# A change to a kernel

A Trainium2 kernel in raw Bass. Each change is traced through the code before it is run; then its result is given, and at the end why.

## The inputs

From the reference program:

~~~python
D_MODEL = 1024
BATCH = 1
SEQ = 512
DEPTH = 4
DEC_BATCH = 8
DEC_SEQ = 1
PAST_LEN = 4096
PAGE_SIZE = 128
N_MIXERS = 3
N_SCONV_LAYERS = (DEPTH + 2) // 3
N_RWKV_LAYERS = (DEPTH + 1) // 3
N_GLA_LAYERS = DEPTH // 3
CONV_W = 3
RMS_EPS = 1e-6
N_MOD = 6
RWKV_HEAD = 64
RWKV_HEADS = D_MODEL // RWKV_HEAD
RWKV_DECAY_LORA = 64
RWKV_A_LORA = 64
RWKV_GATE_LORA = 128
RWKV_GN_EPS = 64e-5
GLA_HEADS = 4
GLA_DK_TOTAL = D_MODEL // 2
GLA_DV_TOTAL = D_MODEL
GLA_DK = GLA_DK_TOTAL // GLA_HEADS
GLA_DV = GLA_DV_TOTAL // GLA_HEADS
GLA_GATE_RANK = 16
GLA_GATE_NORMALIZER = 16.0
GLA_CHUNK = 64
D_FF = ((8 * D_MODEL // 3 + 127) // 128) * 128
kernel_name = 'hybrid_sconv_rwkv7_gla_convffn_adaln_step'
~~~

The reference program's inputs, by name, type and shape:

~~~text
x_prompt: float32 [1, 512, 1024]
x_sample: float32 [8, 1, 1024]
state_conv_a: float32 [2, 8, 2, 1024]
state_shift_b: float32 [1, 8, 1024]
state_wkv_b: float32 [1, 8, 16, 64, 64]
state_gla_c: float32 [1, 8, 4, 128, 256]
state_conv_ffn: float32 [4, 8, 2, 2816]
c_prompt: float32 [1, 1024]
c_sample: float32 [8, 1024]
ada_w: float32 [4, 1024, 6144]
ada_b: float32 [4, 6144]
norm_g: float32 [4, 4, 1024]
sconv_w_in: float32 [2, 1024, 3072]
sconv_conv_w: float32 [2, 3, 1024]
sconv_w_out: float32 [2, 1024, 1024]
rwkv_mu: float32 [1, 6, 1024]
rwkv_w_rkv: float32 [1, 3, 1024, 1024]
rwkv_w0: float32 [1, 1024]
rwkv_w1: float32 [1, 1024, 64]
rwkv_w2: float32 [1, 64, 1024]
rwkv_a0: float32 [1, 1024]
rwkv_a1: float32 [1, 1024, 64]
rwkv_a2: float32 [1, 64, 1024]
rwkv_g1: float32 [1, 1024, 128]
rwkv_g2: float32 [1, 128, 1024]
rwkv_k_k: float32 [1, 1024]
rwkv_k_a: float32 [1, 1024]
rwkv_r_k: float32 [1, 16, 64]
rwkv_lnx_w: float32 [1, 1024]
rwkv_lnx_b: float32 [1, 1024]
rwkv_w_o: float32 [1, 1024, 1024]
gla_w_in: float32 [1, 1024, 3072]
gla_wa1: float32 [1, 1024, 16]
gla_wa2: float32 [1, 16, 512]
gla_ba: float32 [1, 512]
gla_onorm_g: float32 [1, 256]
gla_w_o: float32 [1, 1024, 1024]
ffn_w_up: float32 [4, 1024, 5632]
ffn_conv_w: float32 [4, 3, 2816]
ffn_conv_b: float32 [4, 2816]
ffn_w_down: float32 [4, 2816, 1024]
~~~

## The kernel

This version passes the check below. Parts that the changes do not touch are left out, as marked.

~~~python
import math
from contextlib import ExitStack
import concourse.bass as bass
from concourse import mybir
F32 = mybir.dt.float32
F32R = mybir.dt.float32r
ALU = mybir.AluOpType
ACT = mybir.ActivationFunctionType
AX = mybir.AxisListType
P = 128
D = 1024
TP = 512
# ... lines 13 to 15 left out
KT = D // P
DFF = 2816
FT = DFF // P
NSEQ = 1 + NS
MODT = 6 * KT
GT = 3 * KT
# ... lines 22 to 30 left out
GH = 4
# ... lines 32 to 38 left out
TG = T // NG
SPAN = 3 * TG
# ... lines 41 to 46 stand in the diff
ADA_G = GT // KT
VEC_STEP = 3
# ... lines 49 to 54 left out
def trunk_kernel(nc, A, O, depth):
    ctx = ExitStack()
    with ctx:
        cursor = [(nc.sbuf_base + 63) // 64 * 64]
        def at(name, shape, dt, offset):
            return nc.alloc_sbuf_tensor_at(name, shape, dt, offset=offset)
# ... lines 61 to 71 left out
        proj = at("proj", [P, KT, T], F32, u_off)
        big_off = cursor[0]
# ... lines 74 to 80 left out
        ada_raw = sb("ada_raw", [P, 2, ADA_W])
# ... lines 82 to 203 left out
        shift_rows = at("shift_rows", [NSEQ, D], F32, big_off + 3 * slab_bytes)
        shift_in = at("shift_in", [NS, D], F32, half_off)
        ahead_at = {0: [big_off + 62400 + i * 4 * ADA_W for i in range(6)],
                    2: [big_off + 3 * slab_bytes + 8192 + i * 4 * ADA_W for i in range(6)],
                    "down": [u_off + slab_bytes + i * 4 * ADA_W for i in range(4)]
# ... lines 209 to 214 stand in the diff
        g_so = prod[:, 0, 0:GDV]
        g_sqs = prod[:, 1, 0:KT * NS]
        vec_rows = at("vec_rows", [P, 7, P], F32, big_off)
        x_rows = at("x_rows", [P, 4, D], F32, big_off + 4096)
        xs_rows = at("xs_rows", [NS, D], F32, big_off + 4096 + 16384)
        c_rows = at("c_rows", [NSEQ, D], F32, big_off + 8192 + 16384)
# ... lines 221 to 224 left out
        banks = ctx.enter_context(nc.psum_tensor("banks", [P, 8 * 512], F32))
        bank = [banks[:, i * 512:(i + 1) * 512] for i in range(8)]
        tile_ps = [(bank[0], bank[1]), (bank[2], bank[3])]
# ... lines 228 to 230 left out
        rstd_ps = (bank[5][:, 0:TP], bank[7][:, P:P + NS])
        def sem(name):
            return ctx.enter_context(nc.semaphore(name))
# ... lines 234 to 243 left out
        tile_free = [sem(f"tile_free{i}") for i in range(2)]
# ... lines 245 to 251 stand in the diff
        st_loaded = [sem(f"st_loaded{i}") for i in range(2)]
# ... lines 253 to 268 left out
        rstd_ready, rstd_turned = sem("rstd_ready"), sem("rstd_turned")
# ... lines 270 to 276 stand in the diff
        y_right = sem("y_right")
        y_sample_out = sem("y_sample_out")
        outs_done = sem("outs_done")
        dve_step = sem("dve_step")
# ... lines 281 to 321 left out
        wkv_copied, wkv_out_done = sem("wkv_copied"), sem("wkv_out_done")
# ... lines 323 to 325 left out
        rk_ready, bonus_mm, g_mm, gated, yhi_done, xy_ready = (sem("rk_ready"), sem("bonus_mm"), sem("g_mm"),
# ... lines 327 to 370 left out
        post = 0
        pre = 0
        for l in range(depth):
# ... lines 374 to 386 left out
            phase("out", l, KT // 2, 2, 2, 0, 0, pre=pre,
                  x=((hid_hi, hid_lo, hid_ready, count["unit"] - KT), (u_hi, u_lo, xy_ready, 0),
                     (go_hi, go_lo, xy_ready, KT))[mixer],
                  proj=proj if hid_x else proj_b)
# ... lines 391 to 399 left out
        NBLK, NUNIT = count["blk"], count["unit"]
# ... lines 401 to 410 left out
        HALVES = 2 * depth
        def in_norms(h):
            return 2 <= h < HALVES
# ... lines 414 to 422 stand in the diff
            i = 4 + 2 * (k % 2)
            return bank[i], bank[i + 1]
        def ada_group(p):
            return p["ada"] // GT
        block = ctx.enter_context(nc.Block())
        @block.sync
        def _(sp):
# ... lines 430 to 437 left out
            def ada_columns(h, i):
                src = A["ada_w"][h // 2].rearrange("(k p) c -> p k c", p=P)
                c0 = (h % 2) * GT * P + i // KT * ADA_W
                return src[:, i % KT, c0:c0 + ADA_W]
            def load_ada_pair(h, pair):
                for s in range(2):
                    i = 2 * pair + s
                    a = h * GT + i
                    sp.wait_ge(ada_used, a + 1 - KT if h == 1 else a + 1 if pair > 7 else a - 5)
                    sp.dma_start(ada_raw[:, s, :], ada_columns(h, i)).then_inc(ada_loaded[s], 16)
            def load_ada_slot(p, slot):
                if pair_of(p, slot) is not None:
                    load_ada_pair(p["ada"] // GT, pair_of(p, slot))
            def load_ahead(h, i, first=0):
                sp.dma_start(ahead_of(h)[i][:, :], ada_columns(h, first + i)).then_inc(ada_pro_loaded[i], 16)
            def load_again(h):
                for i in range(6):
# ... lines 455 to 465 stand in the diff
            w = A["ada_w"][0].rearrange("(k p) c -> p k c", p=P)
            for i in range(PRO_STEPS):
                sp.dma_start(ada_pro[i % len(ada_pro)][:, :, :], w[:, :, i * PRO_T * P:(i + 1) * PRO_T * P])\
                  .then_inc(ada_pro_loaded[i], 16)
            sp.wait_ge(st_zeroed, 1)
            for p in plan:
                l, n0, q0, a0 = p["l"], p["blk"], p["unit"], p["ada"]
                j = l // 3
                if p["kind"] == "sconv":
                    w = A["sconv_w_in"][j].rearrange("(k p) c -> p k c", p=P)
                    st = A["state_conv_a"][j].rearrange("b r c -> (b r) c")
                    for it in range(p["iters"]):
                        for e in range(2):
                            m = 2 * it + e
                            q_par = e
                            load_state(q0 + m, st[:, ds(m * P, P)])
# ... lines 482 to 487 stand in the diff
                                    load_ada_slot(p, 3 * it + k // 2)
# ... lines 489 to 525 left out
                elif p["kind"] == "gla":
# ... lines 527 to 531 left out
                    for half in range(2):
                        hs = slice(half * NS * GH // 2, (half + 1) * NS * GH // 2)
                        sp.dma_start(g_sS[:, hs, :], st[:, hs, :]).then_inc(side_loaded, 16)
                elif p["kind"] == "rwkv":
# ... lines 536 to 540 left out
                    for hh in range(2):
                        sp.dma_start(O["wkv_b_prompt"][0, 0].rearrange("(j a) v k -> a v j k", a=2)[hh],
                                     wkv_out[hh * HD:(hh + 1) * HD, :, :]).then_inc(wkv_out_done, 16)
                elif p["kind"] == "out":
                    w = {0: A["sconv_w_out"][j], 1: A["rwkv_w_o"][j % 1], 2: A["gla_w_o"][j % 1]}[l % 3]
                    w = w.rearrange("(k p) c -> p k c", p=P)
# ... lines 547 to 559 stand in the diff
                        st = O["gla_c_sample"][0].rearrange("b h k v -> k (b h) v")
                        sp.wait_ge(gs_ready, NS // 2)
                        for half in range(2):
                            hs = slice(half * NS * GH // 2, (half + 1) * NS * GH // 2)
                            sp.dma_start(st[:, hs, :], g_sS[:, hs, :]).then_inc(gs_out, 16)
# ... lines 565 to 605 left out
            if depth > 1:
                sp.wait_ge(s_state_out, 32)
                sp.wait_ge(shift_out, 32)
                sp.wait_ge(wkv_out_done, 32)
# ... lines 610 to 624 left out
        def _(pool):
# ... lines 626 to 653 left out
            for hh in range(2):
# ... lines 655 to 657 left out
                pstep(pool.affine_select(out=head_ident[rs, :], in_=head_ident[rs, :], compare_op=ALU.not_equal, fill=1.0,
                                         base=0, pattern=[[-1, HD]], channel_multiplier=1))
# ... lines 660 to 671 left out
            def low(n, s):
                pool.wait_ge(hi_done, n + 1)
                pool.tensor_tensor(w_lo[:, s, :, :], w_raw[:, s, :, :], w_hi[:, s, :, :].bitcast(F32),
                                   ALU.subtract).then_inc(lo_done, 1)
            def low_parts(n, s):
                pool.wait_ge(hi_done, n + 1)
                for k in range(0, KT, 2):
                    ins = pool.tensor_tensor(w_lo[:, s, k:k + 2, :], w_raw[:, s, k:k + 2, :],
                                             w_hi[:, s, k:k + 2, :].bitcast(F32), ALU.subtract)
                ins.then_inc(lo_done, 1)
# ... lines 682 to 685 left out
                pool.tensor_tensor(tail[:, e, 2:2 + NS], gate[:, e, TP + 4:GW:3], ones[:, 0:NS], ALU.mult).then_inc(tail_copied, 1)
            low_parts(0, 0)
# ... lines 688 to 694 stand in the diff
                        n, k = n0 + 6 * it + 3 * e, 3 * e
                        low(n + 2, k % 2)
                        low(n + 3, (k + 1) % 2)
                        tails(q0 + 2 * it + e, e, gate_ready)
                        if ahead:
                            low(n + 4, k % 2)
# ... lines 701 to 703 left out
                    conv_tile(p["iters"] - 1, 0, True)
                    conv_tile(p["iters"] - 1, 1, False)
# ... lines 706 to 772 left out
                elif p["kind"] == "rwkv":
                    def first_inverse(w, q, g):
# ... lines 775 to 781 left out
                        pool.tensor_tensor(inv, inv, idb, ALU.add).then_inc(inv_ready, 1)
# ... lines 783 to 807 left out
                    with pool.Fori(0, NCH - 1) as c:
                        scan_step(2 * c + 1, 1)
                        scan_step(2 * c + 2, 0)
                    scan_step(2 * NCH - 1, 1, False)
# ... lines 812 to 820 stand in the diff
                elif p["kind"] == "out":
                    with pool.Fori(0, p["iters"]) as it:
                        for e in range(2):
                            low(n0 + 2 * it + e + 1, (e + 1) % 2)
                elif p["kind"] == "up":
                    def hidden_tile(it, e, ahead):
# ... lines 827 to 833 left out
                    hidden_tile(p["iters"] - 1, 0, True)
                    hidden_tile(p["iters"] - 1, 1, False)
# ... lines 836 to 845 left out
        def _(act):
# ... lines 847 to 859 left out
            def high(n, s):
                act.wait_ge(w_loaded[s], 16 * half_of(n) + 16)
                act.wait_ge(block_done, n + 1)
                act.activation(w_hi[:, s, :, :], w_raw[:, s, :, :], ACT.Copy).then_inc(hi_done, 1)
# ... lines 864 to 874 left out
                act.dma_start(sample, rows[2:2 + NS, e, :]).then_inc(rows_out[e], 16)
# ... lines 876 to 884 stand in the diff
                    if in_norms(half) and k == 1:
                        copy_sums(ADA_G * (half - 1))
                act.wait_ge(sq_used, KT * (i + 1))
                root()
# ... lines 889 to 892 left out
            statistics(0, 0)
            half_of = lambda n: 0
            high(0, 0)
            def copy_sums(group):
                late = 0 if group >= ADA_G else KT
# ... lines 898 to 906 stand in the diff
                if pair is not None and pair % (KT // 2) == KT // 2 - 1:
                    copy_sums((p["ada"] - GT) // KT + pair // (KT // 2))
            def square_last(s, n, index):
                act.wait_ge(sum_ready, index + 1)
                act.wait_ge(block_done, n + 3)
                act.activation(csb[:, 1, 0:HALF], tile_ps[s][0][:, 0:HALF], ACT.Square)
                act.activation(csb[:, 1, HALF:T], tile_ps[s][1][:, 0:HALF], ACT.Square).then_inc(last_squared, 1)
            def evacuate(t_half, s, n, dst):
                act.wait_ge(block_done, n + 3)
                act.activation(dst[:, 0:HALF], tile_ps[s][0][:, 0:HALF], ACT.Copy)
                return act.activation(dst[:, HALF:T], tile_ps[s][1][:, 0:HALF], ACT.Copy)
            for p in plan:
                l, n0, q0, t0 = p["l"], p["blk"], p["unit"], p["tile"]
                last = p["last"]
# ... lines 921 to 927 stand in the diff
                                act.wait_ge(scaled, s + 1)
                                act.activation(dw_hi[:, s, :, :], w_raw[:, s, :, :], ACT.Copy).then_inc(hi_done, 1)
                    else:
                        half_of = lambda _n: n0 // 2
                        high(n0 + 1, 1)
# ... lines 933 to 951 left out
                elif p["kind"] == "post":
                    act.wait_ge(ss_done, p["post"] + 1)
                    root()
                    if n0 < NBLK:
                        half_of = lambda _n: n0 // 2
                        high(n0 + 1, 1)
                elif p["kind"] == "sconv":
                    j = l // 3
                    def conv_tile(it, e, ahead):
# ... lines 961 to 967 left out
                        for i in range(2, 4 + ahead):
                            half_of = lambda _n, i=i: n0 // 2 + 3 * it + (k + i) // 2
# ... lines 970 to 979 left out
                        conv_tile(it, 1, it < p["iters"] - 1)
                elif p["kind"] == "rproj":
# ... lines 982 to 999 left out
                    def rank_tile(s, dst):
                        act.wait_ge(block_done, n0 + 2 + s + 3)
                        act.activation(dst[:, 0:HALF], tile_ps[s][0][:, 0:HALF], ACT.Copy)
                        act.activation(dst[:, HALF:T], tile_ps[s][1][:, 0:HALF], ACT.Copy).then_inc(tile_free[s], 2)
# ... lines 1004 to 1007 left out
                    half_of = lambda _n: n0 // 2 + 2
# ... lines 1009 to 1066 left out
                    for i, dst_slab in enumerate((rw_r, rw_k, rw_v)):
# ... lines 1068 to 1070 left out
                        for b in range(KT):
                            n, e = nb + b, b % 2
                            if not (i == 2 and b == KT - 1 or i == 0 and b == 0):
                                half_of = lambda _n: (n + 1) // 2
# ... lines 1075 to 1086 left out
                elif p["kind"] == "gproj":
# ... lines 1088 to 1092 left out
                    half_of = lambda _n: n0 // 2
                    gate_rank(n0, 0)
                    half_of = lambda _n: n0 // 2 + 1
# ... lines 1096 to 1134 left out
                    for b in range(2, 2 + GT):
                        n, j = n0 + b, b - 2
                        if b < GT + 1:
                            half_of = lambda _n: (n + 1) // 2
# ... lines 1139 to 1162 left out
                elif p["kind"] == "gla":
# ... lines 1164 to 1168 left out
                    half_of = lambda _n: n0 // 2
# ... lines 1170 to 1196 left out
                elif p["kind"] == "rwkv":
                    def exponents(c, q):
                        src, b = rw_G[:, 4 * q:4 * q + 4, ds(HD * c, HD)], bd[q]
                        act.activation(b["Ep"][:, :, 1:HD + 1], src, ACT.Exp)
                        act.activation(b["Em"][:, :, :], src, ACT.Exp, scale=-1.0).then_inc(exp_done, 1)
# ... lines 1202 to 1217 left out
                    def scores_out(w, q, n):
                        j, hh = n // 2, n % 2
                        pair, b, rs = slice(2 * j, 2 * j + 2), bank[4 + (n + 1) % 4], slice((1 - hh) * HD, (2 - hh) * HD)
# ... lines 1221 to 1253 left out
                    def scan_step(c, q, one_more, two_more):
                        w = 2 * c + q
                        for lvl in range(1, NLV):
# ... lines 1257 to 1265 left out
                            else:
                                for k in ((0, 1, 2), (3, 4, 5), (6, 7))[lvl - 1]:
                                    ins = act.activation(bonus_ones[:, k, :], pair_ones[:, :], ACT.Copy,
                                                         scale=vec("rwkv_r_k", k))
# ... lines 1270 to 1308 left out
                        act.activation(gn_tmp[:, k % 2, :], rw_y[:, k, :], ACT.Square).then_inc(csq_done, 1)
# ... lines 1310 to 1321 stand in the diff
                        for e in range(2):
                            n = n0 + 2 * it + e
                            nonlocal half_of
                            half_of = lambda _n, e=e: n0 // 2 + it + (e + 1) // 2
                            high(n + 1, (e + 1) % 2)
                            if final and e:
# ... lines 1328 to 1337 stand in the diff
                    def hidden_tile(it, e, ahead):
                        nonlocal half_of
# ... lines 1340 to 1350 left out
                        half_of = lambda _n: n0 // 2 + 2 * it + e + 1
# ... lines 1352 to 1363 left out
                    hidden_tile(p["iters"] - 1, 0, True)
                    hidden_tile(p["iters"] - 1, 1, False)
                elif p["kind"] == "down":
                    act.activation(warm[:, :], eps_col[:, :], ACT.Sqrt)
                    def down(it, final):
                        for e in range(2):
                            for i in range(3):
                                k = 3 * e + i
                                nonlocal half_of
                                half_of = lambda _n, k=k: n0 // 2 + 3 * it + (k + 1) // 2
# ... lines 1374 to 1398 left out
        def _(pe):
# ... lines 1400 to 1417 left out
                pe.sem_inc(s, 2)
# ... lines 1419 to 1426 stand in the diff
            def ada_columns(raw, k):
                parts = raw.rearrange("p (i g c) -> p g i c", i=2, g=NG)
                for g in range(NG):
                    mm = pe.matmul(acc_ps[g * QUAD:(g + 1) * QUAD, 0:2 * P], cT[:, k, :], parts[:, g, :, :],
                                   start=(k == 0), stop=(k == KT - 1))
                mm.then_inc(ada_used, 1)
            def ada_raw_load(h, pair, s):
                pe.wait_ge(ada_loaded[s], 16 * raw_turn(h, pair) + 16)
                ada_columns(ada_raw[:, s, :], (2 * pair + s) % KT)
            def ada_slot(p, slot):
                pair = pair_of(p, slot)
                if pair is None:
                    return
                h = p["ada"] // GT
                if pair and pair % (KT // 2) == 0:
                    group = pair // (KT // 2) - 1
                    turn_sums((h - 1) * (GT // KT) + group, group * KT)
                for s in range(2):
                    ada_raw_load(h, pair, s)
# ... lines 1446 to 1456 stand in the diff
                for k in range(nk):
                    if ready is not None:
                        pe.wait_ge(ready[0], ready[1] + k + 1)
                    for i, x in enumerate((xh, xl)):
                        for half in range(2):
                            pe.matmul(tile_ps[slot][half][0:width, 0:HALF], w_hi[:, s, k, 0:width],
# ... lines 1463 to 1472 left out
            def gemm_pair(n, pre, xh, xl, ready, hi=(uhi_done, None), weights=(w_hi, w_lo), start=True, stop=True):
                pe.wait_ge(hi_done, n + 2)
                pe.wait_ge(lo_done, n + 4)
                pe.wait_ge(us_ready, pre)
# ... lines 1477 to 1523 left out
            def statistics(i, half=0):
                for k in range(KT):
                    pe.wait_ge(sq_done, KT * i + k + 1)
                    token_sums(sq[:, k % 2, :], k == 0, k == KT - 1).then_inc(sq_used, 1)
                    if in_norms(half):
                        if k == 2:
                            turn_sums(ADA_G * (half - 1), 0)
                        elif 3 <= k < 7:
                            ada_ahead(half, KT + k - 3)
            def spread_rstd(norm):
                pe.wait_ge(rstd_ready, norm + 1)
                row = lambda g: ident[:, g * QUAD:g * QUAD + 1].to_broadcast([P, P])
                pe.matmul(rstd_ps[1], row(NG - 1), rstd[:, NW:NGW], start=True, stop=True).then_inc(rstd_turned, 1)
# ... lines 1537 to 1539 left out
            for i in range(PRO_STEPS + 1):
# ... lines 1541 to 1550 left out
                if i < PRO_STEPS:
                    pe.wait_ge(ada_pro_loaded[i], 16)
# ... lines 1553 to 1560 left out
                if i:
                    pe.wait_ge(pro_mod_copied, i)
                    pe.matmul(ada_ps[:, (i - 1) * NG * NSEQ:i * NG * NSEQ], mod_rows[:, (i - 1) % 2, :], row_groups,
                              start=True, stop=True).then_inc(mod_mm, NG)
            for p in plan:
# ... lines 1566 to 1851 left out
                elif p["kind"] == "rwkv":
# ... lines 1853 to 2028 left out
                    def bonus_of(k):
# ... lines 2030 to 2032 left out
                        pe.matmul(bank[2 + k % 2][:, :], bonus_ones[:, k, :], rw_r[:, k, 0:TP], start=True, stop=True)\
                          .then_inc(bonus_mm, 1)
# ... lines 2035 to 2063 left out
                    mm.then_inc(bonus_mm, 1)
# ... lines 2065 to 2100 left out
                elif p["kind"] == "out":
# ... lines 2102 to 2119 left out
                            if b < NS // 2:
                                sample_products(b)
# ... lines 2122 to 2135 stand in the diff
                                out_block(it, e)
                elif p["kind"] == "up":
# ... lines 2138 to 2155 left out
                elif p["kind"] == "down":
                    if l + 1 < depth:
                        pe.wait_ge(mod_ready, ada_group(p))
                    def down_pair(it):
                        for e in range(2):
                            pe.wait_ge(tile_free[e], t0 // 2 + it + 1)
                            for i, (k0, nk) in enumerate(DOWN_K):
# ... lines 2163 to 2165 left out
                                if l + 1 < depth and k % 2:
                                    ada_slot(p, 3 * it + k // 2)
                                    if 3 * it + k // 2 == GT // 2 - KT:
# ... lines 2169 to 2181 stand in the diff
                for t in range(4):
                    b = bank[t] if k < 4 else bank[Y_RIGHT[t]]
# ... lines 2184 to 2187 left out
        def _(dve):
            step = [0]
            base = [0]
            def link(ins):
                step[0] += 1
                ins.then_inc(dve_step, 1)
                dve.wait_ge(dve_step, base[0] + step[0])
# ... lines 2195 to 2210 left out
            for k in range(KT):
                dve.sem_inc(h_ready, 1)
            def modulation(l, half, mod):
                g = 2 * l + half
                dve.wait_ge(mod_mm, GT * (g + 1) - (KT if g == 1 else 0))
                if True:
# ... lines 2217 to 2221 left out
                    for i in range(2):
                        c0 = col["norm_g"] + (l * 4 + 2 * half + i) * KT
                        gain = vecs[:, c0:c0 + KT].unsqueeze(2).to_broadcast([P, KT, NSEQ])
                        part = mod[:, (i + 1) * KT:(i + 2) * KT, :]
                        ins = dve.tensor_tensor(part, part, gain, ALU.mult)
                        if i == 1:
                            ins.then_inc(mod_ready, 1)
                        else:
                            link(ins)
                dve.wait_ge(mod_ready, g + 1)
# ... lines 2232 to 2237 left out
            for i in range(PRO_STEPS):
# ... lines 2239 to 2241 left out
                if i >= 2:
                    dve.wait_ge(mod_mm, (i - 1) * NG)
# ... lines 2244 to 2248 left out
            def first_modulation():
                dve.wait_ge(mod_mm, 2 * KT)
                bias = vecs[:, col["ada_b"]:col["ada_b"] + 2 * KT].unsqueeze(2).to_broadcast([P, 2 * KT, NSEQ])
                gain = vecs[:, col["norm_g"]:col["norm_g"] + KT].unsqueeze(2).to_broadcast([P, KT, NSEQ])
                scale = mod_m[:, KT:2 * KT, :]
# ... lines 2254 to 2256 left out
                dve.tensor_tensor(scale, scale, gain, ALU.mult).then_inc(mod_ready, 1)
                dve.wait_ge(mod_ready, 1)
            def first_gate():
                dve.wait_ge(mod_mm, 2 * GT)
                c0 = col["ada_b"] + 2 * KT
                bias = vecs[:, c0:c0 + KT].unsqueeze(2).to_broadcast([P, KT, NSEQ])
                c0 = col["norm_g"] + KT
                gain = vecs[:, c0:c0 + KT].unsqueeze(2).to_broadcast([P, KT, NSEQ])
# ... lines 2265 to 2272 stand in the diff
                link(dve.tensor_scalar(conv[:, e, 0:CWD], gate[:, e, 0:CWD], w[0], None, ALU.mult))
                link(dve.scalar_tensor_tensor(conv[:, e, 0:CWD], gate[:, e, 1:1 + CWD], w[1], conv[:, e, 0:CWD],
                                              ALU.mult, ALU.add))
                dve.scalar_tensor_tensor(conv[:, e, 0:CWD], gate[:, e, 2:2 + CWD], w[2], conv[:, e, 0:CWD],
                                         ALU.mult, ALU.add).then_inc(conv_done, 1)
# ... lines 2278 to 2293 left out
            def times_rstd(out, x):
                return dve.tensor_tensor(out[:, 0:TP], x[:, 0:TP], rstd_ps[0], ALU.mult)
            for p in plan:
                l, n0, q0, a0, t0 = p["l"], p["blk"], p["unit"], p["ada"], p["tile"]
                if p["kind"] == "pre":
                    i, mod = p["pre"], p["mod"]
# ... lines 2300 to 2302 left out
                    def normalise(k):
                        if KT * i + k >= 2:
                            dve.wait_ge(usb_done, KT * i + k - 1)
                        times_rstd(normed[:, k % 2, :], h[:, k, :]).then_inc(norm_done, 1)
# ... lines 2307 to 2331 left out
                elif p["kind"] == "post":
                    mod, proj_x = p["mod"], p["proj"]
                    for e in range(2):
                        dve.wait_ge(tile_free[e], t0 // 2 + 1)
                    link(dve.tensor_tensor(s8[:, 0], proj_x[:, :, TP:T], mod[:, 2 * KT:3 * KT, 1:NSEQ], ALU.mult))
                    inverse_root(p["norm"])
                    rs = spread(p["norm"])
# ... lines 2339 to 2353 stand in the diff
                    with dve.Fori(0, p["iters"]) as it:
                        loop_steps(PER, it)
                        for e in range(2):
# ... lines 2357 to 2364 left out
                            dve.tensor_tensor(gate[:, e, TP + 4:GW:3], csb[:, e, TP:T],
                                              tile_ps[sl][1][:, TP - HALF:HALF], ALU.mult).then_inc(gate_ready, 1)
# ... lines 2367 to 2375 left out
                elif p["kind"] == "rproj":
                    dve.wait_ge(shift_turned, 1)
                    link(dve.tensor_copy(prev_s[:, :, :], bank[4][:, 2 * P:2 * P + KT * NS].rearrange("p (k s) -> p k s", k=KT)))
                    dve.wait_ge(usb_done, KT * p["pre"])
# ... lines 2380 to 2385 left out
                    for o, i in enumerate((None, 0, 2, 3)):
                        for k in range(KT):
# ... lines 2388 to 2392 left out
                            else:
                                dve.wait_ge(x_ready, max(m - 3, KT) if o < 3 else m - 1)
                                dve.scalar_tensor_tensor(mix_tile(m), rw_d[:, k, :], vec("rwkv_mu", i * KT + k),
                                                         rw_u[:, k, :], ALU.mult, ALU.add).then_inc(mixed, 1)
# ... lines 2397 to 2538 left out
                elif p["kind"] == "rwkv":
# ... lines 2540 to 2586 left out
                    def mask_scores(w, q, i):
                        dve.wait_ge(tok_ready, 6 * w + i + 1)
                        pair, hh = slice(2 * (i // 2), 2 * (i // 2) + 2), i % 2
# ... lines 2590 to 2602 left out
                    def scan_step(c, q, one_more=True, two_more=True, first=False):
                        w = 2 * c + q
                        samples = (((0,), (1,), (2, 3)), ((4,), (5, 6), (7, 8)))[q]
                        for lvl in range(NLV):
                            for g in range(2):
# ... lines 2608 to 2620 left out
                                dve.tensor_tensor(inv, inv, dv, ALU.add).then_inc(mmt_ready, 1)
# ... lines 2622 to 2671 left out
                    dve.wait_ge(dve_step, base[0] + step[0])
# ... lines 2673 to 2676 left out
                    def centre(k):
                        dve.wait_ge(mean_mm, k + 1 + (k >= 2))
                        dve.scalar_tensor_tensor(rw_y[:, k, 0:TP], bank[k % 2][:, :], -1.0 / HD, rw_y[:, k, 0:TP],
                                                 ALU.mult, ALU.add).then_inc(centred, 1)
                    def value_bonus(k):
                        dve.wait_ge(bonus_mm, k + 1)
# ... lines 2683 to 2696 left out
                    dve.wait_ge(bonus_mm, KT + 1)
# ... lines 2698 to 2703 left out
                    def shifted(k):
                        dve.wait_ge(ynorm_done, KT + k + 2)
                        step[0] += 1
                        dve.scalar_tensor_tensor(rw_y[:, k, 0:TP], rw_y[:, k, 0:TP], vec("rwkv_lnx_b", k),
                                                 rw_v[:, k, 0:TP], ALU.add, ALU.add).then_inc(dve_step, 1)
                    def gate_tile(k, behind):
                        dve.wait_ge(dve_step, base[0] + step[0] - behind)
                        dve.wait_ge(g_mm, k + 1)
                        if k >= 2:
                            dve.wait_ge(xy_ready, k - 1)
                        dve.tensor_tensor(gated_sb[:, k % 2, 0:TP], rw_y[:, k, 0:TP], bank[6 + k % 2][:, :], ALU.mult)\
                           .then_inc(gated, 1)
# ... lines 2716 to 2720 left out
                    link(dve.tensor_tensor(sample(rw_y), sample(rw_y), per_tile("rwkv_lnx_b"), ALU.add))
                    link(dve.tensor_tensor(sample(rw_y), sample(rw_y), sample(rw_v), ALU.add))
                    dve.wait_ge(g_mm, 1)
# ... lines 2724 to 2735 stand in the diff
                    b, s, PER = base[0], step[0], 2 * 3
                    with dve.Fori(0, p["iters"]) as it:
# ... lines 2738 to 2748 left out
                elif p["kind"] in ("out", "down"):
# ... lines 2750 to 2771 left out
                    else:
                        with dve.Fori(0, p["iters"] - 1) as it:
                            loop_steps(4, it)
                            for e in range(2):
# ... lines 2776 to 2785 stand in the diff
                dve.wait_ge(y_turned, 6 + t)
# ... lines 2787 to 2814 left out
~~~

## The check

Each version is built for the chip and then run in the instruction-level simulator with its race detector on. The run must end, and the outputs must be finite and agree with the reference within bounds. A version can fail by a data race, a semaphore race, a deadlock, NaN or inf, wrong values, a read of memory that it has not written, or a refusal by the build. The simulator fills memory that was never written with NaN and refuses most reads of bytes that still belong to an earlier tile. The race detector takes semaphore waits and drains, with what follows from them, as order. Queue order serves between TensorE's matmuls and transposes, except in the row-tile case below; on another engine it does not order a compute instruction's write after an earlier compute instruction's read, whatever the distance. It also counts as data races, when nothing orders them, two engines on one PSUM bank and 32-partition quadrant, reads included; two matmuls from different row tiles of one tiling mode into one bank and quadrant; and two Pool instructions in which different Q7 cores both read or both write the same 16 partitions, the cores being counted from each operand's start partition. A wait on an engine's compute instruction covers its earlier compute instructions. Most reads of SBUF or PSUM bytes last written under another tensor's name are refused, padding included.

## Change 1, to the kernel above

~~~diff
--- before.py
+++ after.py
@@ -41,6 +41,8 @@
 NW = TP // NG
 NGW = NW + NS
 PRO_T = 4
+H_POOL = (0, 2, 4)
+H_DVE = (1, 3, 5, 6, 7)
 PRO_STEPS = 2 * KT // PRO_T
 SUM_STEP = 2
 ADA_W = KT * P
@@ -209,6 +211,7 @@
                     + [big_off + 3 * slab_bytes + i * 4 * ADA_W for i in range(2)]}
         ahead = {key: [at(f"ada_ahead_{key}_{i}", [P, ADA_W], F32, o) for i, o in enumerate(offs)]
                  for key, offs in ahead_at.items()}
+        ahead_gate = ahead[0] + [at(f"ada_gate_{i}", [P, ADA_W], F32, big_off + 33280 + i * 4 * ADA_W) for i in range(2)]
         normed = prod
         usb = conv
         sq = csb
@@ -245,7 +248,6 @@
         ada_loaded = [sem(f"ada_loaded{i}") for i in range(2)]
         pro_mod_mm, pro_mod_copied = sem("pro_mod_mm"), sem("pro_mod_copied")
         ada_pro_loaded = [sem(f"ada_pro_loaded{i}") for i in range(6)]
-        first_gate_done = sem("first_gate_done")
         ada_used = sem("ada_used")
         acc_copied, mod_mm = sem("acc_copied"), sem("mod_mm")
         mod_ready = sem("mod_ready")
@@ -270,7 +272,14 @@
         usb_done = sem("usb_done")
         uhi_done, last_squared = sem("uhi_done"), sem("last_squared")
         u_ready = sem("u_ready")
-        h_ready = sem("h_ready")
+        h_ready, h_added, t_ready = sem("h_ready"), sem("h_added"), sem("t_ready")
+        def wait_h(engine, posts, k):
+            if posts == 0:
+                engine.wait_ge(h_ready, k + 1)
+            elif k in H_POOL:
+                engine.wait_ge(h_added, len(H_POOL) * (posts - 1) + H_POOL.index(k) + 1)
+            else:
+                engine.wait_ge(h_ready, KT + len(H_DVE) * (posts - 1) + H_DVE.index(k) + 1)
         sum_ready = sem("sum_ready")
         y_turned = sem("y_turned")
         y_left = sem("y_left")
@@ -414,9 +423,8 @@
         def pair_of(p, slot):
             pair = slot + (KT if in_norms(p["ada"] // GT) else 0)
             return pair if pair < GT // 2 else None
-        FIRST_GATE = KT // 2
         def raw_turn(h, pair):
-            return pair if h == 1 else GT // 2 + FIRST_GATE + (h - 2) * 6 + {3: 0, 7: 1}.get(pair, pair - 6)
+            return pair if h == 1 else GT // 2 + (h - 2) * 6 + {3: 0, 7: 1}.get(pair, pair - 6)
         def ahead_of(h):
             return ahead["down" if h % 2 else 2 if h == 6 else 0]
         def prep_banks(k):
@@ -455,11 +463,8 @@
                     sp.wait_ge(ada_used, 2 + h * GT + i + 1)
                     load_ahead(h, i, KT)
                 load_ada_pair(h, KT - 1)
-            def load_first_gate(x):
-                for s in range(2):
-                    i = 2 * x + s
-                    sp.wait_ge(ada_used, 2 + 2 * KT + GT + i - 1)
-                    sp.dma_start(ada_raw[:, s, :], ada_columns(0, 2 * KT + i)).then_inc(ada_loaded[s], 16)
+            def load_gate(i):
+                sp.dma_start(ahead_gate[i][:, :], ada_columns(0, 2 * KT + i)).then_inc(ada_pro_loaded[(i + PRO_STEPS) % 6], 16)
             def load_state(q, src):
                 sp.wait_ge(st_turned, q + 1)
                 sp.dma_start(st_in[0:2 * NS, q_par, :], src).then_inc(st_loaded[q_par], 16)
@@ -482,6 +487,8 @@
                             for i, part in enumerate((1, 2, 0)):
                                 k = 3 * e + i
                                 load_block(n0 + 6 * it + k, k % 2, w[:, :, ds((part * KT + m) * P, P)])
+                                if l == 0 and it and k % 2 == 0 and 3 * it + k // 2 - 3 < KT:
+                                    load_gate(3 * it + k // 2 - 3)
                                 if it == 0 and k == 1 and in_norms(2 * l + 1):
                                     load_again(2 * l + 1)
                                 if k % 2:
@@ -547,13 +554,13 @@
                     h = 2 * l + 2
                     for b in range(2 if l % 3 == 2 else 0, 2 * p["iters"]):
                         load_block(n0 + b, b % 2, w[:, :, b * P:(b + 1) * P])
-                        if l == 0 and b < FIRST_GATE:
-                            load_first_gate(b)
                         if b == 4 and in_norms(h):
                             load_ada_pair(h, 3)
                             sp.wait_ge(block_done, n0 + 3)
                             if l % 3 == 2:
                                 sp.wait_ge(gS_out, 16)
+                            if l == 0:
+                                sp.wait_ge(ada_used, 2 + 2 * GT)
                             for i in range(6):
                                 load_ahead(h, i)
                     if l % 3 == 2:
@@ -688,7 +695,13 @@
             for p in plan:
                 n0, q0 = p["blk"], p["unit"]
                 last = p["last"]
-                if p["kind"] == "post" and n0 < NBLK or p["kind"] == "pre" and p["pre"] == 0:
+                if p["kind"] == "post":
+                    if n0 < NBLK:
+                        low_parts(n0 + 1, 1)
+                    for i, k in enumerate(H_POOL):
+                        pool.wait_ge(t_ready, len(H_POOL) * p["post"] + i + 1)
+                        pool.tensor_tensor(h[:, k, 0:TP], h[:, k, 0:TP], p["proj"][:, k, 0:TP], ALU.add).then_inc(h_added, 1)
+                elif p["kind"] == "pre" and p["pre"] == 0:
                     low_parts(n0 + 1, 1)
                 elif p["kind"] == "sconv":
                     def conv_tile(it, e, ahead):
@@ -812,9 +825,9 @@
                     pool.wait_ge(bd_ready, 2 * NCH)
                     for k in range(KT):
                         pool.tensor_tensor(rw_r[:, k, :], rw_r[:, k, :], rw_k[:, k, :], ALU.mult).then_inc(rk_ready, 1)
+                    pool.wait_ge(bonus_mm, KT + 1)
+                    low_parts(n0, n0 % 2)
                     for k in range(KT):
-                        if k == 7:
-                            low(n0, n0 % 2)
                         pool.wait_ge(yhi_done, k + 1)
                         pool.tensor_tensor(u_lo[:, k, 0:TP], gated_sb[:, k % 2, 0:TP], u_hi[:, k, 0:TP].bitcast(F32),
                                            ALU.subtract).then_inc(xy_ready, 1)
@@ -876,9 +889,9 @@
             def root():
                 act.activation(std[:, 0:NGW], sums_ps[:, 0:NGW], ACT.Sqrt, bias=eps_col[:, 0:1],
                                scale=1.0 / D).then_inc(std_done, 1)
-            def statistics(i, hs, half=0):
+            def statistics(i, posts, half=0):
                 for k in range(KT):
-                    act.wait_ge(h_ready, hs + k + 1)
+                    wait_h(act, posts, k)
                     if KT * i + k >= 2:
                         act.wait_ge(sq_used, KT * i + k - 1)
                     act.activation(sq[:, k % 2, :], h[:, k, :], ACT.Square).then_inc(sq_done, 1)
@@ -898,9 +911,9 @@
                 act.wait_ge(ada_used, 2 + GT + KT * (group + 1) - late)
                 act.wait_ge(mod_mm, GT + KT * group - late)
                 act.activation(acc_sb[:, :], acc_ps[:, 0:2 * P], ACT.Copy).then_inc(acc_copied, 1)
-            def copy_first_gate():
-                act.wait_ge(ada_used, 2 + GT + KT * ADA_G)
-                act.wait_ge(mod_mm, 2 * KT + GT)
+            def copy_gate_sums():
+                act.wait_ge(ada_used, 2 + 2 * GT)
+                act.wait_ge(mod_mm, 2 * GT - KT)
                 act.activation(acc_sb[:, :], acc_ps[:, 0:2 * P], ACT.Copy).then_inc(acc_copied, 1)
             def sums_behind(p, slot):
                 pair = pair_of(p, slot)
@@ -921,7 +934,7 @@
                 if p["kind"] == "pre":
                     i = p["pre"]
                     if i:
-                        statistics(i, KT * p["post"], p["half"])
+                        statistics(i, p["post"], p["half"])
                         if p["full"]:
                             act.wait_ge(block_done, n0 + 2)
                             for s in range(2):
@@ -1310,12 +1323,12 @@
                     act.wait_ge(var_mm, KT)
                     act.activation(std[:, 0:TG], bank[4][:, 0:TG], ACT.Sqrt, bias=eps_gn[:, 0:1], scale=1.0 / HD)\
                        .then_inc(gstd_done, 1)
+                    act.wait_ge(wkv_out_done, 32)
+                    half_of = lambda _n: n0 // 2
+                    high(n0, n0 % 2)
                     for k in range(KT):
                         act.wait_ge(gated, k + 1)
                         act.activation(u_hi[:, k, 0:TP], gated_sb[:, k % 2, 0:TP], ACT.Copy).then_inc(yhi_done, 1)
-                    act.wait_ge(wkv_out_done, 32)
-                    half_of = lambda _n: n0 // 2
-                    high(n0, n0 % 2)
                 elif p["kind"] == "out":
                     act.activation(warm[:, :], eps_col[:, :], ACT.Sqrt)
                     def out_pair(it, final):
@@ -1328,10 +1341,11 @@
                                 square_last(e, n, 2 * l)
                             dst = p["proj"][:, ds(2 * it + e, 1), :].rearrange("p a t -> p (a t)")
                             evacuate(None, e, n, dst).then_inc(tile_free[e], 1)
-                    with act.Fori(0, p["iters"] - 1) as it:
+                    if l == 0:
+                        out_pair(0, False)
+                        copy_gate_sums()
+                    with act.Fori(1 if l == 0 else 0, p["iters"] - 1) as it:
                         out_pair(it, False)
-                    if l == 0:
-                        copy_first_gate()
                     out_pair(p["iters"] - 1, True)
                 elif p["kind"] == "up":
                     act.activation(warm[:, :], eps_col[:, :], ACT.Silu)
@@ -1419,8 +1433,9 @@
             pe.sem_inc(ada_used, 2 + 2 * KT)
             row_groups = ident[:, :].rearrange("p (g c) -> p g c", g=NG)[:, :, 0:NSEQ]
             def turn_sums(group, first_tile):
-                late = group < ADA_G
-                pe.wait_ge(acc_copied, group + (1 if late else 2) if group >= 0 else ADA_G + 1)
+                pe.wait_ge(acc_copied, group + 1 if group < ADA_G else group + 2)
+                turn_copied(first_tile)
+            def turn_copied(first_tile):
                 for i in range(2):
                     pe.matmul(ada_ps[:, ds((first_tile + i * NG) * NSEQ, NG * NSEQ)], acc_sb[:, i * P:(i + 1) * P],
                               row_groups, start=True, stop=True).then_inc(mod_mm, NG)
@@ -1446,11 +1461,10 @@
             def ada_ahead(h, i):
                 if i == 0:
                     pe.wait_ge(mod_ready, h)
-                    pe.wait_ge(first_gate_done, 1)
                 if i % KT >= 6:
                     ada_raw_load(h, i // 2, i % 2)
                 else:
-                    pe.wait_ge(ada_pro_loaded[i % KT], 16 * (2 * (h - 2) + i // KT + (2 if i % KT < PRO_STEPS else 1)))
+                    pe.wait_ge(ada_pro_loaded[i % KT], 16 * (2 * (h - 2) + i // KT + 3))
                     ada_columns(ahead_of(h)[i % KT][:, :], i % KT)
             def gemm(n, s, slot, xh, xl, k0, nk, start, stop, ready=None, width=P, between=None):
                 pe.wait_ge(hi_done, n + 1)
@@ -2122,14 +2136,15 @@
                     elif l == 0:
                         for b in range(2 * p["iters"]):
                             out_block(b // 2, b % 2)
-                            if 1 <= b <= FIRST_GATE:
-                                for s in range(2):
-                                    pe.wait_ge(ada_loaded[s], 16 * (GT // 2 + b - 1) + 16)
-                                    if b == 1 and s == 0:
-                                        pe.wait_ge(mod_ready, 2)
-                                    ada_columns(ada_raw[:, s, :], 2 * (b - 1) + s)
-                            if b == 2 * p["iters"] - 2:
-                                turn_sums(-1, 0)
+                            if b == 0:
+                                pe.wait_ge(mod_ready, 2)
+                                for i in range(6):
+                                    pe.wait_ge(ada_pro_loaded[i], 32)
+                                for i in range(KT):
+                                    ada_columns(ahead_gate[i][:, :], i)
+                            if b == 3:
+                                pe.wait_ge(acc_copied, ADA_G + 1)
+                                turn_copied(0)
                     else:
                         with pe.Fori(0, p["iters"]) as it:
                             for e in range(2):
@@ -2169,13 +2184,12 @@
                                         turn_sums((a0 - GT) // KT + ADA_G - 1, GT - KT)
                     for it in range(p["iters"]):
                         down_pair(it)
-            h_first = KT * 2 * depth
-            pe.wait_ge(h_ready, h_first + 1)
+            wait_h(pe, 2 * depth, 1)
             for k in range(KT):
                 mm = pe.transpose(bank[Y_RIGHT[k // 4]][0:NS, (k % 4) * P:(k % 4 + 1) * P], h[:, k, TP:T], ident[:, :])
             mm.then_inc(y_turned, 1)
             for k in range(KT):
-                pe.wait_ge(h_ready, h_first + k + 1)
+                wait_h(pe, 2 * depth, k)
                 if k == 4:
                     pe.wait_ge(y_sample_out, 1)
                     pe.wait_ge(y_left, 2)
@@ -2265,8 +2279,7 @@
                 gate_rows = mod_m[:, 2 * KT:3 * KT, :]
                 link(dve.tensor_tensor(gate_rows, ada_ps[:, 0:KT * NSEQ].rearrange("p (t s) -> p t s", s=NSEQ), bias,
                                        ALU.add))
-                dve.tensor_tensor(gate_rows, gate_rows, gain, ALU.mult).then_inc(first_gate_done, 1)
-                dve.wait_ge(first_gate_done, 1)
+                link(dve.tensor_tensor(gate_rows, gate_rows, gain, ALU.mult))
             first_modulation()
             def conv3(q, e, name, row0, m, ft):
                 w = [vec(name, row0 + j * ft + m) for j in range(3)]
@@ -2339,15 +2352,35 @@
                     link(dve.tensor_tensor(s8[:, 0], s8[:, 0], rs, ALU.mult))
                     link(dve.tensor_tensor(h[:, :, TP:T], h[:, :, TP:T], s8[:, 0], ALU.add))
                     spread_all(p["norm"])
-                    for k in range(KT + 1):
-                        if k < KT:
-                            step[0] += 1
-                            times_rstd(proj_x[:, k, :], proj_x[:, k, :]).then_inc(dve_step, 1)
-                        if k:
-                            dve.wait_ge(dve_step, base[0] + step[0] - (k < KT))
-                            dve.scalar_tensor_tensor(h[:, k - 1, 0:TP], proj_x[:, k - 1, 0:TP],
-                                                     mod[:, 2 * KT + k - 1, 0:1], h[:, k - 1, 0:TP], ALU.mult,
-                                                     ALU.add).then_inc(h_ready, 1)
+                    scaled_at = {}
+                    def scale(k):
+                        if k in H_POOL:
+                            dve.scalar_tensor_tensor(proj_x[:, k, 0:TP], proj_x[:, k, 0:TP], mod[:, 2 * KT + k, 0:1],
+                                                     rstd_ps[0], ALU.mult, ALU.mult).then_inc(t_ready, 1)
+                            return
+                        step[0] += 1
+                        scaled_at[k] = base[0] + step[0]
+                        dve.tensor_tensor(t_ps(k), proj_x[:, k, 0:TP], rstd_ps[0], ALU.mult).then_inc(dve_step, 1)
+                    def t_ps(k):
+                        i = H_DVE.index(k) % 4
+                        return tile_ps[i // 2][i % 2][:, 0:TP]
+                    def add(k):
+                        dve.wait_ge(dve_step, scaled_at[k])
+                        dve.scalar_tensor_tensor(h[:, k, 0:TP], t_ps(k), mod[:, 2 * KT + k, 0:1], h[:, k, 0:TP],
+                                                 ALU.mult, ALU.add).then_inc(h_ready, 1)
+                    scale(0)
+                    scale(1)
+                    scale(2)
+                    add(1)
+                    scale(3)
+                    scale(4)
+                    add(3)
+                    scale(5)
+                    scale(6)
+                    add(5)
+                    scale(7)
+                    add(6)
+                    add(7)
                 elif p["kind"] == "sconv":
                     j = l // 3
                     b, s, PER = base[0], step[0], 2 * 3
@@ -2724,12 +2757,12 @@
                     link(dve.tensor_tensor(s8[:, 0], sample(rw_y), columns(5, 3 * KT * NS), ALU.mult))
                     link(dve.tensor_copy(sample(u_hi), s8[:, 0]))
                     dve.tensor_tensor(sample(u_lo), s8[:, 0], sample(u_hi).bitcast(F32), ALU.subtract)
+                    gate_tile(0, 0)
                     shifted(1)
-                    gate_tile(0, 1)
                     for k in range(2, KT):
                         scaled(k)
+                        gate_tile(k - 1, 0)
                         shifted(k)
-                        gate_tile(k - 1, 1)
                     gate_tile(KT - 1, 0)
                     link(dve.memset(gate[:, :, 0:2], 0.0))
                 elif p["kind"] == "up":
@@ -2776,10 +2809,10 @@
                                 link(square(it, e))
                                 link(dve.tensor_tensor(csb[:, 0, :], csb[:, 0, :], csb[:, 1, :], ALU.add))
                         after_loop(b, s, 4, p["iters"] - 1)
+                    if p["kind"] == "out" and l == 0:
+                        first_gate()
                     link(square(p["iters"] - 1, 0))
                     dve.tensor_tensor(csb[:, 0, :], csb[:, 0, :], csb[:, 1, :], ALU.add).then_inc(sum_ready, 1)
-                    if p["kind"] == "out" and l == 0:
-                        first_gate()
                     if p["kind"] == "down" and l + 1 < depth:
                         modulation(l + 1, 0, mod_m)
             for t in (0, 2):
~~~

### Trace

**Step 1. Hunks in order.**
- Constants `H_POOL`, `H_DVE`: split of the eight h tiles.
- `ahead_gate`: six slabs of `ahead[0]` plus two at `big_off + 33280`.
- `first_gate_done` removed; `h_added`, `t_ready` and `wait_h` added.
- `raw_turn` loses `FIRST_GATE`; `load_gate` replaces `load_first_gate` on `ada_pro_loaded`.
- sconv loads gate columns; out (l == 0) adds a wait on `ada_used`.
- Pool post: adds `proj` into h for k = 0, 2, 4. Pool rwkv: `low_parts` moved ahead of the loop.
- ACT: `statistics` through `wait_h`; `copy_gate_sums` after the first out pair; rwkv `high` moved up.
- PE: `turn_sums`/`turn_copied`, the `ada_ahead` wait, gate columns at b == 0, turn at b == 3, final transposes through `wait_h`.
- DVE: `first_gate` link; post rewritten with scaled tiles in `tile_ps` (banks 0-3); rwkv gate order; `first_gate` moved.

**Step 2. Gate loads.** The index is 3*it + k//2 - 3 with k in 0, 2, 4. Trip it=1 gives 0, 1, 2; it=2 gives 3, 4, 5; it=3 gives 6, 7 (8 is refused by `< KT`). All eight are issued if there are four trips. Semaphores (i+4)%6 are 4, 5, 0, 1, 2, 3, 4, 5. With prologue increments on 0-3, every one ends at 32, and PE waits for 32 on all six. The next wait is 16*(0+0+3) = 48, the third load. The counts agree. What else lives at `big_off + 33280` during sconv stands in omitted lines.

**Step 3. Gate sums.** `ada_used` starts at 18, takes 24 from half 1 to give 42, and 8 from the gate to give 50. `copy_gate_sums` waits for 2 + 48 = 50. `mod_mm` is 16 + 24 = 40 before it, which is 2*GT - KT. `turn_copied(0)` adds 2*NG = 8, giving 48, and `first_gate` waits for 2*GT = 48. `acc_copied` is ADA_G + 1 = 4 after the copy, and PE waits for that at b == 3.

**Step 4. Can that order lock?** ACT runs `out_pair(0)`, which gives `high` for n0+1 and n0+2 and evacuates units 0 and 1. PE needs only those for blocks 0 to 2, and loads the gate columns after block 0. The copy then passes and ACT goes on to it=1, which supplies block 3. SP reloads `ahead[0]` only after `ada_used` reaches 50, so the slabs are not overwritten early. No cycle shows.

**Step 5. Post on Pool.** `scale(0)`, `scale(2)` and `scale(4)` raise `t_ready` three times per post. Pool waits for 3*post + i + 1, then adds in SBUF, legal for GpSimd. Is h[k] then read too early? ACT waits on `h_added` for 3*(posts-1) + index + 1, matching. DVE's later normalising comes behind the statistics chain, which has those waits in it. `low_parts(n0 + 1, 1)` waits on ACT's `high`, which ACT issues after `root()` and before it needs any new h.

**Step 6. Post on DVE, its own banks.** `t_ps` gives k=1 bank 0, k=3 bank 1, k=5 bank 2, k=6 bank 3, k=7 bank 0 again. `scale(7)` writes bank 0 after `add(1)` read it. `add(3)` waits on `scaled_at[3]`, whose instruction follows `add(1)`, and a wait covers earlier ones, so this reuse is ordered. Operands: `tensor_tensor` takes one PSUM input (`rstd_ps`) and one SBUF; `add` takes one PSUM input (`t_ps`) and h. Both are fp32, and the Trainium skill's PSUM page allows at most one PSUM tensor input and 4-byte writes. The entry wait on `tile_free` covers ACT's evacuation.

**Step 7. Banks 0-3 against PE between phases.** Previously post scaled `proj_x` in SBUF, so DVE did not write banks 0-3 there. After an inner post, PE's next block GEMMs need u, which needs the RMS over all eight h tiles; those follow `add(7)`. That closes the inner posts.

**Step 8. Banks 0-3 after the last post.** Here PE has no statistics. Depth is 4, so `wait_h(pe, 8, 1)` asks `h_ready` >= 8 + 35 + 0 + 1 = 44, which is `add(1)` of the eighth post. The sample transposes go to `Y_RIGHT` banks. Then k = 0: `wait_h(pe, 8, 0)` asks `h_added` >= 21 + 0 + 1 = 22, Pool's add of h[0], which needs only `scale(0)`. The next printed lines are `for t in range(4):` and `b = bank[t] if k < 4 else bank[Y_RIGHT[t]]`, so h[0] is transposed into banks 0, 1, 2 and 3.

What is DVE doing then? After `add(1)` it still has `scale(3)` into bank 1, `add(3)` from bank 1, `scale(5)` into bank 2, `scale(6)` into bank 3 and `scale(7)` into bank 0. Does a wait order PE after them? The waits on `y_sample_out` and `y_left` stand under `if k == 4`. For k = 1 the wait is again 44, and for k = 2 it is `h_added` 23, from `scale(2)`. k = 3 waits for 45, `add(3)`, still before `scale(5)`. DVE waits on nothing from PE between these either. The transpose lines themselves are omitted, but the printed target and waits place them there.

So PE's 128-column writes and DVE's 512-column writes share banks and quadrants, even the same bytes, with no order. `scale(3)` over bank 1 could also erase the transposed h[0]. The Trainium skill's PSUM page calls two engines in one bank and quadrant at once a collision, reads included.

**Step 9. Remaining places.** In rwkv, `gate_tile(0, 0)` waits for all prior steps, and later `gate_tile(k - 1, 0)` comes before `shifted(k)`, so its full wait includes `shifted(k - 1)`. `high(n0)` and `low_parts(n0)` move earlier behind `wkv_out_done` and `bonus_mm`; the aliases of the weight buffers there are omitted.

**Step 10. Weighing.** The gate counts and slab reuse agree as far as printed. The unordered use of banks 0-3 by PE transposes and DVE scaling in the last post follows from printed waits and exists on every schedule. The race detector should report it; wrong values would be only a later consequence. The forecast is a data race on PSUM.

Verdict before the run: it fails with a data race (chance of passing: 5 in 100).

### Result

The version failed with a data race.

~~~text
PsumBankConflict: PSUM bank conflict (core 0): PE WRITE(banks) and the earlier DVE WRITE(banks) both use PSUM bank 1, partitions 0-31, and nothing orders them: the earlier instruction is DVE instruction #2045 and engine PE is only synchronized with DVE instructions through #2044.
Prior Instruction I-28802 : DVE TensorTensor out=[dt.float32@banks_set+512:[[4096, 128], [1, 512]]] in=[dt.float32@proj_52_set+1560:[[4160, 128], [1, 512]], dt.float32@banks_set+2560:[[4096, 128], [1, 512]]] op=AluOpType.mult  update:S[dve_step]++1
Current Instruction I-25739 :  PE Matmult out=[dt.float32@banks_set+512:[[4096, 128], [1, 128]]] in=[dt.float32@ident_64_set:[[128, 128], [1, 128]], dt.float32@h_49_set+128:[[4160, 128], [1, 128]]] start_tensor_calc=True stop_tensor_calc=True is_transpose=True tile_size=(128, 128) tile_position=(0, 0) 
~~~

## Trying a fix

Step 8 found this: PE Matmult I-25739 is the transpose of h[0] into bank 1, and DVE #2045 is `scale(3)`, one past #2044, `add(1)`, through which PE is synchronized. PE needs `add(7)` before banks 0-3; one wait ahead of the loop supplies it.

~~~diff
--- before.py
+++ after.py
@@ -2189,4 +2189,5 @@
                 mm = pe.transpose(bank[Y_RIGHT[k // 4]][0:NS, (k % 4) * P:(k % 4 + 1) * P], h[:, k, TP:T], ident[:, :])
             mm.then_inc(y_turned, 1)
+            wait_h(pe, 2 * depth, KT - 1)
             for k in range(KT):
                 wait_h(pe, 2 * depth, k)
~~~

The new wait asks `h_ready` for 8 + 35 + 4 + 1 = 48, which `add(7)` of the eighth post gives, so every scaled tile in banks 0-3 has been written and read first. That post needs nothing from PE's final transposes, so no cycle arises. The Pool tiles keep their waits on `h_added`. Left-out output copies and their buffers are the remaining risk, but they now start only later. Chance of passing: 88 in 100.

The patched version passed the check.

The pass confirms that one wait for `h_ready` 48 orders the final transposes into banks 0-3 behind DVE's part of the eighth post. It does not prove each hunk apart, and the patched version was not run on a chip. The patch cures the fault. It gives up the overlap of the transposes of tiles 0 to 6 with that post's remaining DVE work; sample transposes, Pool additions and scratch tiles stay. The forecast on output copies was a guess at left-out lines.

## Why change 1 failed

The deciding rule, that two engines on one PSUM bank and quadrant need an order between them, comes from the check and the message. Before the change, the post scaled `proj_x` in SBUF, so early transposes met no DVE write in banks 0 to 3. The Trainium skill's PSUM page agrees for the chip: an overlap raises `PSUM_COLLISION` and mostly drops the DVE write. Even without one, either's data can be lost where both write the same bytes.

The trace in hindsight. The forecast was right. Step 8 decided it: its 44, 22, 23 and 45 recount correctly, and it names the reported bank and pair. Step 6's bank map (k = 3 to bank 1) also holds.

A small slip stands in step 1: "`low_parts` moved ahead of the loop". The removed call was `low(n0, n0 % 2)` at k == 7, and `low_parts(n0, n0 % 2)` replaces it.

The gate counts 32, 48, 50, 40 and 48 recount correctly. The patched version keeps every hunk of the change and passes, so what steps 2 to 7 and 9 accept is borne out for the check, the hunks taken together. Steps 2, 7 and 9 rested partly on left-out lines, as did the transpose call in step 8, which the message then confirmed.

To carry over. When a change makes an engine use PSUM banks as scratch in a stage run many times, check the last run separately: list what follows it in those banks, and see whether the waits ahead of the first access to each bank cover the last scratch access to that bank or only an early tile.
